# A change to a kernel

A Trainium2 kernel in raw Bass. Each change is traced through the code before it is run; then its result is given, and at the end why.

## The inputs

From the reference program:

~~~python
D_MODEL = 1024
BATCH = 1
SEQ = 512
DEPTH = 2
N_A_LAYERS = DEPTH // 2
N_B_LAYERS = DEPTH - N_A_LAYERS
Q_BLOCK = 128
NEG_INF = -1e30
NORM_EPS = 1e-6
NSA_HEADS = 16
NSA_GROUPS = 4
NSA_HPG = NSA_HEADS // NSA_GROUPS
NSA_DH = 64
CMP_BLOCK = 32
CMP_STRIDE = 16
CMP_HIDDEN = 256
SLC_BLOCK = 64
SLC_TOP = 16
WINDOW = 512
FORCE_SCORE = 1e4
NSA_IN_WIDTH = NSA_HEADS * NSA_DH + 6 * NSA_GROUPS * NSA_DH + 3 * NSA_HEADS
MLA_HEADS = 8
QK_NOPE = 128
QK_ROPE = 64
MLA_V = 128
Q_LORA = 384
KV_LORA = 256
ROPE_THETA = 10000.0
FFN_HIDDEN = -(-8 * D_MODEL // (3 * 256)) * 256
_gather_bg = jax.vmap(jax.vmap(lambda src, idx: src[idx]))
N_MIXERS = 2
N_GDN_LAYERS = (DEPTH + N_MIXERS - 1) // N_MIXERS
N_GLA_LAYERS = DEPTH // N_MIXERS
CHUNK = 64
CONV_K = 4
GDN_HEADS = 8
GDN_DK = 128
GDN_DV = 256
GDN_KEY = GDN_HEADS * GDN_DK
GDN_VAL = GDN_HEADS * GDN_DV
GDN_QKV = 2 * GDN_KEY + GDN_VAL
GDN_IN = GDN_QKV + GDN_VAL + 2 * GDN_HEADS
GLA_HEADS = 4
GLA_DK = 128
GLA_DV = 256
def setup_inputs(seed=0):
    out = dict(first_inputs(seed))
    for name, value in second_inputs(seed + 1).items():
        if name != "x":
            out[name + "_2"] = value
    return out
def setup_inputs(seed=0):
    import zlib
    import numpy as np
    out = dict(_drawn_inputs(seed))
    spreads = {}
    factors = {'a_attn_norm': 3.999,
     'a_q_norm': 8.0,
     'a_kcmp_norm': 8.0,
     'a_kslc_norm': 8.0,
     'a_kwin_norm': 8.0,
     'a_cmp_pos_k': 8.0,
     'a_cmp_pos_v': 5.612,
     'a_cmp_k_b1': 8.0,
     'a_cmp_v_b1': 8.0,
     'kv_norm': 8.0,
     'kv_c_norm': 8.0,
     'kv_k_norm': 8.0,
     'b_attn_norm': 8.0,
     'b_q_a_norm': 8.0,
     'b_q_norm': 8.0,
     'gdn_norm_w_2': 8.0,
     'gla_b_gk_2': 6.682,
     'gla_norm_w_2': 8.0}
    for name, (base, spread) in spreads.items():
        noise = np.random.default_rng([zlib.crc32(name.encode()), seed]).standard_normal(out[name].shape)
        drawn = base * np.exp(spread * noise) if base else spread * noise
        out[name] = jnp.asarray(drawn.astype(out[name].dtype))
    for name, factor in factors.items():
        out[name] = (out[name] * factor).astype(out[name].dtype)
    return out
~~~

## The kernel

This version passes the check below. Parts that the changes do not touch are left out, as marked.

~~~python
from contextlib import ExitStack
import numpy as np
import concourse.bass as bass
from concourse import mybir
P = 128
F32, F32R = mybir.dt.float32, mybir.dt.float32r
ALU = mybir.AluOpType
ACT = mybir.ActivationFunctionType
AX_X = mybir.AxisListType.X
T = 512
D = 1024
TT = T // P
DC = D // P
# ... lines 14 to 23 left out
FFN = 2816
FC = FFN // P
GDN_HEADS, GDN_DK, GDN_DV = 8, 128, 256
GLA_HEADS, GLA_DK, GLA_DV, GLA_RANK = 4, 128, 256, 16
NORM_EPS, LN_EPS, RMS_EPS, L2_EPS = 1e-6, 1e-5, 1e-6, 1e-6
# ... lines 29 to 71 left out
def build_in(nc, io, ctx):
# ... lines 73 to 80 left out
    def S(name):
        if name not in sems:
            sems[name] = nc.alloc_semaphore(name + half[0])
        return sems[name]
    xT = sb("xT", DC, T)
# ... lines 86 to 88 left out
    ident = sb("ident", P)
    ones = sb("ones", P)
    mean_of = sb("mean_of", P)
    var = sb("var", T)
# ... lines 93 to 102 left out
    ps = ctx.enter_context(nc.psum_tensor("ps", [P, 8, 512], F32))
# ... lines 104 to 128 left out
    def V(name, k=0, n=1):
        return vec[:, VEC[name][0] + k:VEC[name][0] + k + n]
# ... lines 131 to 147 left out
    mm = nc.tensor.matmul
    def high(out, src):
        return nc.vector.tensor_copy(out, src)
    def low(out, src, hi, engine=nc.vector):
# ... lines 152 to 157 left out
        mm(out, w_hi, x_hi, start=start, stop=False, skip_group_check=skip_group_check)
        mm(out, w_hi, x_lo, start=False, stop=False, skip_group_check=skip_group_check)
        return mm(out, w_lo, x_hi, start=False, stop=stop, skip_group_check=skip_group_check)
    def split_panel(dve, link, slot, i=0):
# ... lines 162 to 169 left out
    def token_sums(out, squares):
        for t in range(TT):
            for e, sq in enumerate(squares):
                last = mm(out[:, t:t + 1], sq[:, t * P:(t + 1) * P], ones[0:sq.shape[0], 0:1], start=e == 0, stop=e == len(squares) - 1)
        return last
# ... lines 175 to 177 left out
    NJ = CMP_BLOCK
# ... lines 179 to 246 left out
        before = [u for u in range(w) if TURNS[u][2] == TURNS[w][2]]
# ... lines 248 to 299 left out
    def sp_nsa(sp):
# ... lines 301 to 304 left out
        def x_chunk(c):
            sp.dma_start(xT[:, c, :], io["x"][:, c, :]).then_inc(S(f"x{c}_landed"), 16)
# ... lines 307 to 331 left out
    def pe_nsa(pe):
# ... lines 333 to 513 left out
        def values(v):
            pair, pieces = pair_step(v)
            bank = 6 + pair % 2
            if v % PAIR_STEPS == 0:
# ... lines 518 to 523 left out
                rows = slice(pair % 2 * 2 * NJ, (pair % 2 + 1) * 2 * NJ)
# ... lines 525 to 587 left out
    def act_nsa(act):
        def upper_x(c):
            act.wait_ge(S(f"x{c}_landed"), 16)
            nc.scalar.activation(h_hi[:, c, :], xT[:, c, :], ACT.Copy, scale=V("a_attn_norm", c)).then_inc(S("n_x_upper"), 1)
            nc.scalar.activation(n_squares[:, c, :], xT[:, c, :], ACT.Square).then_inc(S("n_x_square"), 1)
        def upper(p):
            slot, i = nsa_slot(p)
            act.wait_ge(landed[slot], (act_panels.done[slot] + i + 1) * 16)
            nc.scalar.copy(hi_ring[slot][:, :, :], ring[slot][:, :, :]).then_inc(S("n_upper"), 1)
# ... lines 597 to 609 left out
        def std(p):
# ... lines 611 to 613 left out
            nc.scalar.activation(at, at, ACT.Sqrt).then_inc(S("n_std"), 1)
        def save_keys(p, t):
            await_turned(act, (p, t))
            br = p - N_KSL
            nc.scalar.activation(kT[:, br * GROUPS:(br + 1) * GROUPS, tok(t)], ps[:, turn_bank((p, t)), :].rearrange("p (g n) -> p g n", g=GROUPS),
                                 ACT.Copy, scale=V(("kslc_norm", "kwin_norm")[br])).then_inc(S("n_read_a"), 1)
# ... lines 620 to 638 left out
        def save_pc(g):
            await_turned(act, ("pc", g))
            nc.scalar.copy(pcT[:, g, :], ps[:, turn_bank(("pc", g)), :]).then_inc(S("n_read_a"), 1)
# ... lines 642 to 645 left out
        nc.scalar.copy(flat2(gate_hi[:, :, :]), gate_w).then_inc(S("n_gate_upper"), 1)
# ... lines 647 to 649 left out
        nc.scalar.copy(gate_rows, ps[0:3 * HEADS, turn_bank("gate_rows"), :]).then_inc(S("n_read_a"), 1)
# ... lines 651 to 653 left out
        nc.scalar.activation(n_rstd, n_rstd, ACT.Sqrt).then_inc(S("n_rstd"), 1)
# ... lines 655 to 701 left out
        nc.scalar.activation(kc_sum, kc_sum, ACT.Sqrt).then_inc(S("n_kcmp_scalar"), 1)
# ... lines 703 to 722 left out
        def turned(v):
# ... lines 724 to 726 left out
            nc.scalar.copy(pT[v % 2][:, :, :], ps[:, 4:6, :]).then_inc(S("n_pT"), 1)
        def upper_out(n):
# ... lines 729 to 731 left out
            rows = slice(n % 4 * 4, n % 4 * 4 + 4)
            nc.scalar.copy(hi_ring[slot][:, rows, :], ring[slot][:, rows, :]).then_inc(S("n_upper"), 1)
        def upper_o(pair):
            act.wait_ge(S("n_valued"), (pair + 1) * PAIR_STEPS)
            nc.scalar.copy(h_hi[:, pair, :], ps[:, 6 + pair % 2, :]).then_inc(S("n_o_upper"), 1)
# ... lines 737 to 761 left out
    def dve_nsa(dve, link):
# ... lines 763 to 799 left out
        nc.vector.tensor_scalar(n_eps, x_sum, NORM_EPS / D, NORM_EPS * NORM_EPS, ALU.mult, ALU.add).then_inc(S("n_read_x"), 1)
        dve.wait_ge(S("n_read_x"), 1)
        nc.vector.tensor_scalar(n_rstd, x_sum, 1.0 / D, NORM_EPS, ALU.mult, ALU.add).then_inc(S("n_rvar"), 1)
        dve.wait_ge(S("n_rstd"), 1)
        nc.vector.reciprocal(n_r, n_rstd).then_inc(S("n_r"), 1)
# ... lines 805 to 843 left out
        def normed(p):
# ... lines 845 to 890 left out
        normed(N_KW)
# ... lines 892 to 894 left out
        normed(N_Q0)
# ... lines 896 to 902 left out
        nc.vector.tensor_scalar(kc_sum, kc_sum, 1.0 / DH, NORM_EPS, ALU.mult, ALU.add).then_inc(S("n_kcmp_vector"), 1)
        dve.wait_ge(S("n_kcmp_scalar"), 2)
        link(nc.vector.reciprocal(kc_sum, kc_sum))
# ... lines 906 to 908 left out
        for half in range(2):
            last = nc.vector.tensor_scalar(by_group(kbd)[:, :, half, :], ps[:, turn_bank("kcmp"), 0:P].rearrange("p (g j) -> p g j", g=GROUPS),
                                           V("kcmp_norm"), mask_k[:, half:half + 1], ALU.mult, ALU.mult)
# ... lines 912 to 918 left out
        normed(N_Q[1])
# ... lines 920 to 928 left out
        normed(N_Q[2])
# ... lines 930 to 951 left out
        def inverse_sums(v):
            dve.wait_ge(S("n_exp"), ops_before(v + 1))
            sums = psum[v % NB][:, 0:2 * len(pair_step(v)[1])]
            nc.vector.reciprocal(sums, sums).then_inc(S("n_inv"), 1)
# ... lines 956 to 965 left out
        def lower_out(n):
            slot, i = nsa_slot(N_OUT + n // 4)
            dve.wait_ge(S("n_upper"), uppers.index(N_OUT) + n + 1)
            rows = slice(n % 4 * 4, n % 4 * 4 + 4)
            low(lo_ring[slot][:, rows, :], ring[slot][:, rows, :], hi_ring[slot][:, rows, :]).then_inc(split[slot] if n % 4 == 3 else S("out_lower"), 1)
# ... lines 971 to 1013 left out
        dve_ffn_start(dve, link, "ffn0", "ffn_norm0", out_ready)
# ... lines 1015 to 1040 left out
    X11, X21, X22, U1, T2, T3, T4 = range(7)
# ... lines 1042 to 1057 left out
    ffn_x = {"ffn0": (late_x[0][1], late_x[1][1]), "ffn1": (upper_half[1], lower_half[1])}
    ffn_x = {f: [part.rearrange("p (k t) -> p k t", k=DC) for part in parts] for f, parts in ffn_x.items()}
    ffn_act = {"ffn0": tiles(late_x[0][0]) + tiles(late_x[1][0]), "ffn1": tiles(upper_half[0]) + tiles(lower_half[0])}
    ffn_act = {f: [six[:, n, :] for n in range(6)] + later for f, later in ffn_act.items()}
    low_of = {"ffn0": {X11: (ahead6, 0), U1: (ahead6, 1), X21: (ahead6, 2), X22: (ahead6, 3), T2: (upper_half, 0), T3: (upper_half, 1), T4: (upper_half, 2)},
              "ffn1": {X11: (all14, 8), U1: (all14, 9), X21: (all14, 10), X22: (all14, 11), T2: (all14, 0), T3: (all14, 1), T4: (all14, 2)}}
    high_of = {"ffn0": {X11: (ahead6, 4), X21: (ahead6, 5), X22: (lower_half, 0), U1: (lower_half, 1), T2: (lower_half, 2), T3: (lower_half, 3), T4: (upper_half, 3)},
               "ffn1": {X11: (all14, 12), X21: (all14, 13), X22: (all14, 3), U1: (all14, 4), T2: (all14, 5), T3: (all14, 6), T4: (all14, 7)}}
    x_plain = {f: [piece(*low_of[f][x])[0] for x in range(7)] for f in low_of}
    x_low = {f: [piece(*low_of[f][x])[1] for x in range(7)] for f in low_of}
    x_high = {f: [piece(*high_of[f][x])[1] for x in range(7)] for f in high_of}
    x_by_halves = {"ffn0": (ahead6[0], 0), "ffn1": (all14[0], 8)}
    def act_parts(f, n):
        hi, lo = [flat2(part[f][(X11, X21)[n // 2]]) for part in (x_high, x_low)]
        cols = slice(n % 2 * T, (n % 2 + 1) * T)
        return hi[:, cols], lo[:, cols]
# ... lines 1074 to 1079 stand in the diff
    GU_SLOTS = {"ffn0": (3, 0, 2), "ffn1": (0, 2, 3)}
    DOWN_SLOTS = {"ffn0": (0, 2, 3, 1), "ffn1": (2, 3, 0, 1)}
    GU_BANKS = [(0, 1), (2, 3), (4, 5)]
    Y_BANK, SUM_BANK = 6, 7
    def gu_slot(f, b):
        return GU_SLOTS[f][b % 3]
    def gu_count(f, slot):
# ... lines 1087 to 1097 left out
    def ffn_split(f, p):
        return sum(gu_slot(f, b) == down_slot(f, p) for b in range(PLAIN_PANELS)) + p // SLOTS
    def nth(b):
        return b - PLAIN_PANELS + 1
    SUM_ORDER = ("s1", "s3", "s2", "s4")
    def summed(name, b):
        return (b - PLAIN_PANELS) * len(SUM_ORDER) + SUM_ORDER.index(name) + 1
    HIGH_ORDER = ("m11", "m12", "m22", "s1", "s3", "s2", "s4")
    def raised(name, b):
        return (b - PLAIN_PANELS) * len(HIGH_ORDER) + HIGH_ORDER.index(name) + 1
    EARLY_LOWS, LATE_LOWS = ("m11", "s1", "m12"), ("s2", "s3", "s4", "m22")
    FIRST_LOWS = [(name, PLAIN_PANELS + later) for name, later in
                  (("m11", 0), ("m12", 0), ("s1", 0), ("s2", 0), ("m11", 1), ("m12", 1), ("s3", 0), ("s4", 0), ("s1", 1), ("m22", 0))]
    LOW_AT = {key: n + 1 for n, key in enumerate(FIRST_LOWS)}
    for panel in range(PLAIN_PANELS + 1, FC):
# ... lines 1113 to 1115 left out
            for name in EARLY_LOWS:
                LOW_AT[name, panel + 1] = len(LOW_AT) + 1
    PRODUCT_AT, OUT_AT, COMBINED_AT = {}, {}, {}
    for panel in range(PLAIN_PANELS - 1, FC):
        for table, names in [(PRODUCT_AT, (("p6", 0), ("p2", 1), ("p7", 0), ("p3", 0), ("p5", 1))), (OUT_AT, (("u2", 0), ("y", 1), ("p5", 1))),
                             (COMBINED_AT, (("c22", 0), ("c11", 1), ("c12", 0)))]:
# ... lines 1122 to 1128 stand in the diff
    FFN_DONE.update({f"top{n}": 16 * sum(b % 3 == n for b in range(PLAIN_PANELS, FC)) for n in range(3)})
    def after(f, name, n):
        return n + (FFN_DONE[name] if f == "ffn1" else 0)
    X_HIGH_ORDER = (X11, X21, X22, U1, T3, T2, T4)
    X_LOW_ORDER = (X11, X21, U1, T2, T3, X22, T4)
    def block_of(ring_part, slot, n):
        return flat2(ring_part[slot][:, :, :])[:, n * BLOCK_COLS:(n + 1) * BLOCK_COLS]
    def weights(f, name, b):
# ... lines 1137 to 1141 left out
        if (b - PLAIN_PANELS) % 2 == 0:
# ... lines 1143 to 1146 left out
    def sp_ffn(sp, f):
        src = io[f"{f}_gate_up_w"]
        for b in range(FC):
            slot, i = gu_slot(f, b), b // 3
            if b < PLAIN_PANELS:
# ... lines 1152 to 1154 left out
            if b < 2 * PLAIN_PANELS:
# ... lines 1156 to 1169 left out
    def act_ffn_start(act, f, gain):
        for c in range(DC):
            act.wait_ge(S("ffn_x_added"), after(f, "x_added", c + 1))
            nc.scalar.activation(ffn_x[f][0][:, c, :], xT[:, c, :], ACT.Copy, scale=V(gain, c)).then_inc(S("ffn_x_upper"), 1)
            if c >= 3:
                act.wait_ge(S("ffn_squares_added"), after(f, "squares_added", c - 2))
            nc.scalar.activation(ffn_square[c % 2] if c else ffn_total, xT[:, c, :], ACT.Square).then_inc(S("ffn_squared"), 1)
    def dve_ffn_start(dve, link, f, gain, out_ready):
        x_hi, x_lo = ffn_x[f]
        for n in range(DC + 1):
            if n < DC:
                out_ready(n)
                nc.vector.tensor_tensor(xT[:, n, :], xT[:, n, :], ps[:, n, :], ALU.add).then_inc(S("ffn_x_added"), 1)
            if n:
                c = n - 1
                dve.wait_ge(S("ffn_x_upper"), after(f, "x_upper", n))
                nc.vector.scalar_tensor_tensor(x_lo[:, c, :], xT[:, c, :], V(gain, c), x_hi[:, c, :].bitcast(F32), ALU.mult, ALU.subtract)\
                    .then_inc(S("ffn_x_split"), 1)
            if n >= 2:
                dve.wait_ge(S("ffn_squared"), after(f, "squared", n))
                if n > 2:
                    dve.wait_ge(S("ffn_squares_added"), after(f, "squares_added", n - 2))
                nc.vector.tensor_tensor(ffn_total, ffn_total, ffn_square[(n - 1) % 2], ALU.add).then_inc(S("ffn_squares_added"), 1)
            if n == 4:
                dve.wait_ge(S("ffn_x_added"), after(f, "x_added", 4))
                dve.sem_inc(S("ffn_pair_free"))
                dve.sem_inc(S("ffn_pair_free"))
            if n == 6:
                dve.wait_ge(S("ffn_x_added"), after(f, "x_added", 6))
# ... lines 1199 to 1201 left out
    def pe_ffn(pe, f):
        x_hi, x_lo = ffn_x[f]
        def plain(b):
            slot = gu_slot(f, b)
            w_hi, w_lo = split_ready(pe, slot, b // 3)
            pe.wait_ge(S("ffn_pair_free"), after(f, "pair_free", b + 1))
            for up in range(2):
                for k in range(DC):
                    if b == 0 and not up:
                        pe.wait_ge(S("ffn_x_split"), after(f, "x_split", k + 1))
                    last = mm3(ps[:, GU_BANKS[b][up], :], (w_hi[:, up * DC + k, :], w_lo[:, up * DC + k, :]), (x_hi[:, k, :], x_lo[:, k, :]), k == 0, k == DC - 1)
# ... lines 1213 to 1219 stand in the diff
            pe.wait_ge(S("ffn_low"), after(f, "low", LOW_AT[name, b]))
            if b == PLAIN_PANELS:
                pe.wait_ge(S("ffn_x_low"), after(f, "x_low", X_LOW_ORDER.index(x) + 1))
            for k in range(KQ):
                rows = slice(k * P, (k + 1) * P)
                last = mm3(ps[:, bank, 0:HT], (w_hi[:, rows], w_lo[:, rows]), (x_high[f][x][:, k, :], x_low[f][x][:, k, :]), begins and k == 0, k == KQ - 1,
                           skip_group_check=not begins)
            return last
        def first(b):
            pe.wait_ge(S("ffn_pair_free"), after(f, "pair_free", b + 1))
            product(b, "m11", X11, GU_BANKS[b % 3][0], True)
        def second(b):
            if nth(b) > 1:
                pe.wait_ge(S("ffn_moved_out"), after(f, "moved_out", OUT_AT["y", b - 1]))
            product(b, "m12", X21, Y_BANK, True).then_inc(S("ffn_product"), 1)
# ... lines 1235 to 1242 left out
        def third(b):
            pe.wait_ge(S("ffn_moved_out"), after(f, "moved_out", OUT_AT["p5", b]))
            product(b, "s4", X22, GU_BANKS[b % 3][1], False).then_inc(S("ffn_product"), 1)
# ... lines 1246 to 1272 left out
        for b in range(PLAIN_PANELS):
            plain(b)
        first(PLAIN_PANELS)
        second(PLAIN_PANELS)
        fifth(PLAIN_PANELS)
        for b in range(PLAIN_PANELS, FC - 1):
# ... lines 1279 to 1287 left out
        pe.wait_ge(S("ffn_pair_free"), after(f, "pair_free", PLAIN_PANELS + FC - 2))
        down_first(SUM_BANK, 2)
# ... lines 1290 to 1294 left out
        pe.wait_ge(S("ffn_pair_free"), after(f, "pair_free", PLAIN_PANELS + FC - 1))
# ... lines 1296 to 1299 left out
        pe.wait_ge(S("ffn_pair_free"), after(f, "pair_free", PLAIN_PANELS + FC))
# ... lines 1301 to 1307 left out
        for b in range(PLAIN_PANELS):
# ... lines 1309 to 1311 left out
    def act_ffn(act, f):
        def raise_x(x):
            if x in (X11, X21, X22):
                act.wait_ge(S("ffn_normed"), after(f, "normed", KQ if x == X11 else DC))
            else:
                act.wait_ge(S("ffn_x_summed"), after(f, "x_summed", (T3, U1, T2, T4).index(x) + 1))
            nc.scalar.activation(x_high[f][x], x_plain[f][x], ACT.Copy, scale=-1.0 if x == T2 else 1.0).then_inc(S("ffn_x_high"), 1)
        def raise_w(b, *names):
            for name in names:
# ... lines 1321 to 1324 left out
                else:
                    act.wait_ge(S("ffn_sum"), after(f, "sum", summed(name, b)))
                plain, _, hi = weights(f, name, b)
                nc.scalar.copy(hi, plain).then_inc(S("ffn_high"), 1)
        def silu(b):
            if b < PLAIN_PANELS:
                act.wait_ge(S("ffn_scaled"), after(f, "scaled", b + 1))
# ... lines 1332 to 1334 left out
        def u2_out(b):
            act.wait_ge(S("ffn_product"), after(f, "product", PRODUCT_AT["p6", b]))
            nc.scalar.copy(ffn_u2, ps[:, GU_BANKS[b % 3][0], 0:HT]).then_inc(S("ffn_moved_out"), 1)
        def y_out(b):
            act.wait_ge(S("ffn_product"), after(f, "product", PRODUCT_AT["p2", b]))
            if nth(b) > 1:
                act.wait_ge(S("ffn_combined"), after(f, "combined", COMBINED_AT["c11", b - 1]))
            nc.scalar.copy(ffn_y, ps[:, Y_BANK, 0:HT]).then_inc(S("ffn_moved_out"), 1)
        def p5_out(b):
            act.wait_ge(S("ffn_product"), after(f, "product", PRODUCT_AT["p5", b]))
            if nth(b) > 1:
# ... lines 1346 to 1358 stand in the diff
            raise_x(x)
        raise_w(b, "s1", "s3", "s2", "s4")
        silu(1)
        raise_w(b + 1, "m11", "m12")
        y_out(b)
        raise_w(b + 1, "m22", "s1", "s3", "s2")
# ... lines 1365 to 1367 left out
        for b in range(PLAIN_PANELS, FC):
# ... lines 1369 to 1375 left out
            silu(b)
            if b + 2 < FC:
                raise_w(b + 2, "s4")
            if b + 1 < FC:
                p5_out(b + 1)
        ffn_passed(f, act_panels)
# ... lines 1382 to 1397 stand in the diff
                dve.wait_ge(S("ffn_x_summed"), after(f, "x_summed", earlier))
            nc.vector.tensor_tensor(flat2(x_plain[f][out]), flat2(a), flat2(b), op).then_inc(S("ffn_x_summed"), 1)
        def lower_x(*pieces):
            for x in pieces:
                dve.wait_ge(S("ffn_x_high"), after(f, "x_high", X_HIGH_ORDER.index(x) + 1))
                out, plain, hi = [flat2(part[f][x]) for part in (x_low, x_plain, x_high)]
                if x == T2:
                    last = nc.vector.scalar_tensor_tensor(out, plain, -1.0, hi.bitcast(F32), ALU.mult, ALU.subtract)
                else:
                    last = low(out, plain, hi)
                last.then_inc(S("ffn_x_low"), 1)
        def gate_scaled(b):
# ... lines 1410 to 1415 stand in the diff
            link(nc.vector.tensor_tensor(ffn_silu[b % 2], ffn_silu[b % 2], var[:], ALU.mult))
            panel_done(dve, dve_panels, gu_slot(f, b), b // 3)
            nc.vector.scalar_tensor_tensor(ffn_act[f][b], ps[:, GU_BANKS[b][1], :], -1.0, ffn_silu[b % 2], ALU.mult, ALU.mult).then_inc(S("ffn_pair_free"), 1)
        def add_w(b, *names):
            plain = {name: weights(f, name, b)[0] for name in HIGH_ORDER}
            m21 = plain["s3"]
            for name in names:
                if name == "s1":
                    top_landed(dve, f, b)
                    bottom_landed(dve, dve_panels, f, b)
                    if b == PLAIN_PANELS:
# ... lines 1427 to 1432 left out
                elif name == "s2":
                    if nth(b) > 2:
                        dve.wait_ge(S("ffn_product"), after(f, "product", PRODUCT_AT["p6", b - 2]))
                    dve.wait_ge(S("ffn_sum"), after(f, "sum", summed("s1", b)))
                    last = nc.vector.tensor_tensor(plain["s2"], plain["s1"], plain["m11"], ALU.add)
                else:
                    if nth(b) > 2:
                        dve.wait_ge(S("ffn_product"), after(f, "product", PRODUCT_AT["p3", b - 2]))
                    dve.wait_ge(S("ffn_sum"), after(f, "sum", summed("s2", b)))
# ... lines 1442 to 1448 left out
        def c11(b):
            dve.wait_ge(S("ffn_pair_free"), after(f, "pair_free", PLAIN_PANELS + b - 1))
            dve.wait_ge(S("ffn_moved_out"), after(f, "moved_out", OUT_AT["y", b]))
            nc.vector.tensor_tensor(ffn_silu[b % 2][:, 0:HT], ps[:, GU_BANKS[b % 3][0], 0:HT], ffn_y, ALU.add).then_inc(S("ffn_combined"), 1)
        def c22(b):
            dve.wait_ge(S("ffn_pair_free"), after(f, "pair_free", PLAIN_PANELS + b))
# ... lines 1455 to 1473 left out
                last = high(act_parts(f, p % 2 * 2 + kk)[0], ffn_act[f][2 * p + kk])
            link(last)
            for kk in kks:
                hi, lo = act_parts(f, p % 2 * 2 + kk)
                low(lo, ffn_act[f][2 * p + kk], hi).then_inc(S("ffn_act_split"), 1)
        b = PLAIN_PANELS
# ... lines 1480 to 1490 stand in the diff
        add_w(b, "s2", "s4")
        gate_scaled(1)
        lower_x(X11)
        lower_w(b, "m11")
        plain_act(0)
        lower_x(X21)
# ... lines 1497 to 1501 left out
        gate_scaled(2)
# ... lines 1503 to 1510 left out
        lower_x(X22)
# ... lines 1512 to 1516 left out
        for b in range(PLAIN_PANELS, FC):
            if b == PLAIN_PANELS:
# ... lines 1519 to 1521 left out
            if b > PLAIN_PANELS:
# ... lines 1523 to 1527 left out
            if b > PLAIN_PANELS:
# ... lines 1529 to 1557 left out
    def dve_ffn_add(dve, f, n):
# ... lines 1559 to 1562 left out
        nc.vector.tensor_tensor(xT[:, n, :], xT[:, n, :], ps[:, n, :], ALU.subtract).then_inc(S("ffn_added"), 1)
# ... lines 1564 to 1610 left out
    def mla_pieces(p):
        if p < LAT_PANELS:
            for k in range(2):
                at = k * (LQ + LKV)
                yield slice(at, at + LQ), V("b_attn_norm", 2 * p + k)
                yield slice(at + LQ, at + LQ + LKV), V("kv_norm", 2 * p + k)
        elif p <= P_V:
            for k in range(KVC):
                yield slice(k * 1024, (k + 1) * 1024), V("kv_c_norm", k)
        else:
            for k in range(QLC):
                yield slice(k * T, (k + 1) * T), V("b_q_a_norm", k)
# ... lines 1623 to 1659 left out
    def pe_mla(pe):
# ... lines 1661 to 1681 left out
        def turn_kv(t):
            pe.wait_ge(S("m_zkv_out"), t + 1)
            for c in range(KVC):
                last = nc.tensor.transpose(ps[:, 2 * t + 1, c * P:(c + 1) * P], zst[:, t, LQ + c * P:LQ + (c + 1) * P], ident[:])
# ... lines 1686 to 1831 left out
    def act_mla(act):
# ... lines 1833 to 1839 left out
        def upper_x(c):
            act.wait_ge(S("ffn_added"), after("ffn0", "added", c + 1))
            nc.scalar.copy(h_hi[:, c, :], xT[:, c, :]).then_inc(S("m_x_upper"), 1)
# ... lines 1843 to 1852 left out
        for t in range(TT):
            act.wait_ge(S("m_zq"), t + 1)
            nc.scalar.copy(zst[:, t, 0:LQ], ps[:, 2 * t, 0:LQ]).then_inc(S("m_zq_out"), 1)
        for t in range(TT):
            act.wait_ge(S("m_kv_turned"), t + 1)
            nc.scalar.copy(h_hi[:, QLC:QLC + KVC, tokens(t)], ps[:, 2 * t + 1, 0:KV_LORA].rearrange("p (c n) -> p c n", c=KVC)).then_inc(S("m_kv_upper"), 1)
        def upper_q(t):
            act.wait_ge(S("m_q_turned"), t + 1)
            nc.scalar.copy(h_hi[:, 0:QLC, tokens(t)], ps[:, 2 * t, 0:LQ].rearrange("p (c n) -> p c n", c=QLC)).then_inc(S("m_q_upper"), 1)
# ... lines 1862 to 1866 left out
        nc.scalar.activation(lat_std[:, :, :], lat_std[:, :, :], ACT.Sqrt).then_inc(S("m_lat_std"), 1)
# ... lines 1868 to 1872 left out
        def key_std(j):
# ... lines 1874 to 1876 left out
            nc.scalar.activation(at, at, ACT.Sqrt).then_inc(S("m_k_std"), 1)
# ... lines 1878 to 1914 left out
        for n in range(Q_FIRST, UNITS_M):
# ... lines 1916 to 1918 left out
            nc.scalar.copy(staging[m % 4], ps[:, 2 * (n % TT) + 1, :]).then_inc(S("m_q_out"), 1)
# ... lines 1920 to 1932 left out
        def turned(v):
# ... lines 1934 to 1937 left out
            nc.scalar.copy(mpT[v % 2][:, :, 0:n], ps[:, 4:6, 0:n]).then_inc(S("m_pT"), 1)
        def upper_o(v):
            pair, t, n = m_step(v)
            act.wait_ge(S("m_valued"), v + 1)
            nc.scalar.copy(o_parts(pair)[0][:, :, tokens(t)], ps[:, 6 + v % 2, 0:SPAN].rearrange("p (h n) -> p h n", h=2)).then_inc(S("m_o_upper"), 1)
        def upper_out(n):
# ... lines 1944 to 1946 left out
            rows = slice(n % 4 * 4, n % 4 * 4 + 4)
            nc.scalar.copy(hi_ring[slot][:, rows, :], ring[slot][:, rows, :]).then_inc(S("m_out_upper"), 1)
# ... lines 1949 to 1958 left out
    def query_std(act, b):
        act.wait_ge(S("m_q_var"), b + 1)
        at = q_inv[:, :, b * TT:(b + 1) * TT]
        nc.scalar.activation(at, at, ACT.Sqrt).then_inc(S("m_q_std"), 1)
    def dve_mla_tail(dve, link):
# ... lines 1964 to 1970 left out
        def lower_x(c):
            dve.wait_ge(S("m_x_upper"), c + 1)
            low(h_lo[:, c, :], xT[:, c, :], h_hi[:, c, :]).then_inc(S("m_x_split"), 1)
        return lower, lower_x
    def dve_mla(dve, link, lower):
# ... lines 1976 to 2016 left out
        nc.vector.reciprocal(lat_inv[:, :, :], lat_std[:, :, :]).then_inc(S("m_lat_inv"), 1)
# ... lines 2018 to 2128 left out
        def lower_out(n):
            slot, i = mla_slot(P_OUT + n // 4)
            dve.wait_ge(S("m_out_upper"), n + 1)
            rows = slice(n % 4 * 4, n % 4 * 4 + 4)
            low(lo_ring[slot][:, rows, :], ring[slot][:, rows, :], hi_ring[slot][:, rows, :]).then_inc(split[slot] if n % 4 == 3 else S("out_lower"), 1)
# ... lines 2134 to 2160 left out
    def pool_mla(pool):
        for c in range(DC):
            pool.wait_ge(S("ffn_added"), after("ffn0", "added", c + 1))
            if c == 0:
                nc.gpsimd.tensor_tensor(x_squares, xT[:, 0, :], xT[:, 0, :], ALU.mult).then_inc(S("m_x_step"), 1)
                continue
            nc.gpsimd.tensor_tensor(x_square, xT[:, c, :], xT[:, c, :], ALU.mult).then_inc(S("m_x_step"), 1)
# ... lines 2168 to 2177 left out
    HALF = P // 2
# ... lines 2179 to 2201 left out
    halves = [slice(0, HALF), slice(HALF, P)]
# ... lines 2203 to 2254 left out
    def act_gdn_early(act):
        def upper(slot):
            act.wait_ge(landed[slot], (act_panels.done[slot] + 1) * 16)
            nc.scalar.copy(hi_ring[slot][:, :, :], ring[slot][:, :, :]).then_inc(S("g_early_upper"), 1)
        upper(2)
        for c in range(DC):
            act.wait_ge(S("ffn_added"), after("ffn1", "added", c + 1))
            nc.scalar.copy(h_hi[:, c, :], xT[:, c, :]).then_inc(S("g_x_upper"), 1)
        upper(3)
    def dve_gdn_early(dve, link):
        dve.wait_ge(S("g_early_upper"), 1)
        low(lo_ring[2][:, :, :], ring[2][:, :, :], hi_ring[2][:, :, :]).then_inc(split[2], 1)
        for c in range(DC + 1):
            if c < DC:
                dve_ffn_add(dve, "ffn1", c)
            if c:
                dve.wait_ge(S("g_x_upper"), c)
                low(h_lo[:, c - 1, :], xT[:, c - 1, :], h_hi[:, c - 1, :]).then_inc(S("ffn_x_split"), 1)
# ... lines 2273 to 2277 left out
    def pe_gdn_early(pe):
        w_hi, w_lo = split_ready(pe, 1, 0)
        pe.wait_ge(S("ffn_added"), after("ffn1", "added", PROJ_BANK + 1))
        for k in range(DC - 1):
            pe.wait_ge(S("ffn_x_split"), after("ffn1", "x_split", DC + k + 1))
# ... lines 2283 to 2296 left out
    def pe_gdn(pe):
# ... lines 2298 to 2342 left out
        def q_sums(h):
            pe.wait_ge(S("g_sq"), h + 1)
            token_sums(ps[:, 4, 0:TT], [q_sq]).then_inc(S("g_ss"), 1)
# ... lines 2346 to 2557 left out
        project(0, 2, 0, DC, first=True)
# ... lines 2559 to 2565 left out
        project(0, 3, 3, DC, first=True)
# ... lines 2567 to 2577 left out
    def act_gdn(act):
# ... lines 2579 to 2587 left out
        def upper(slot, h):
            act.wait_ge(landed[slot], (h + act_panels.done[slot] + 1) * 16)
            nc.scalar.copy(flat2(hi_ring[slot][:, :, :]), flat2(ring[slot][:, :, :])).then_inc(S(f"g_high{slot}"), 1)
        def scale_x():
            for c in range(DC):
                act.wait_ge(S("ln_centred"), c + 1)
                nc.scalar.activation(xT[:, c, :], xT[:, c, :], ACT.Copy, scale=DEEP_ALPHA).then_inc(S("g_xscaled"), 1)
# ... lines 2595 to 2606 left out
        def chain(i, h, first=False):
# ... lines 2608 to 2615 left out
            for l in range(1, LEVELS):
                act.wait_ge(S("g_xt"), i * (LEVELS - 1) + l)
                if l == 1:
                    b = XR_BANKS[l - 1][0]
                    nc.scalar.copy(in_pairs(R), ps[:, b:b + 2, 0:2 * P].rearrange("p a (t c) -> p a t c", t=2)[:, :, :, HALF:P]).then_inc(S("g_x"), 1)
                elif l < LEVELS - 2:
                    b = XR_BANKS[l - 1][0]
                    nc.scalar.copy(XR[:, :, :].rearrange("p (a t) c -> p a (t c)", a=2), ps[:, b:b + 2, 0:2 * P]).then_inc(S("g_x"), 1)
                elif l == LEVELS - 2:
                    nc.scalar.copy(in_pairs(X), by_quadrant(XR_BANKS[l - 1])).then_inc(S("g_x"), 1)
                else:
                    nc.scalar.copy(X1[:, :, :], ps[:, X1_BANK, 0:2 * HALF].rearrange("p (t c) -> p t c", t=2)).then_inc(S("g_x"), 1)
# ... lines 2628 to 2662 left out
            def root(a):
                act.wait_ge(S("g_ovar"), i + a + 1)
                nc.scalar.activation(o_rs[:, 2 * a:2 * a + 2], o_rs[:, 2 * a:2 * a + 2], ACT.Sqrt).then_inc(S("g_ostd"), 1)
            def y_upper(a):
                act.wait_ge(S("g_yT"), i + a + 1)
                for e in range(VC):
                    nc.scalar.activation(y_hi[:, e, a * 2 * P:(a + 1) * 2 * P], y_turned(e, a), ACT.Copy, scale=V("gdn_norm", e)).then_inc(S("g_yupper"), 1)
# ... lines 2670 to 2676 left out
            if h is None:
# ... lines 2678 to 2680 left out
                nc.scalar.activation(ln_b0_scaled, V("ln_b0", 0, DC), ACT.Copy, scale=DEEP_ALPHA).then_inc(S("ln0_bias_scaled"), 1)
                act.wait_ge(landed[1], (act_panels.done[1] + GH + 1) * 16)
                nc.scalar.copy(flat2(hi_ring[1][:, :, :]), flat2(ring[1][:, :, :])).then_inc(S("l_first_upper"), 1)
                return
            act.wait_ge(S("g_ovar"), i + 1)
            nc.scalar.activation(o_rs, o_rs, ACT.Sqrt).then_inc(S("g_ostd"), 1)
            act.wait_ge(S("g_yT"), i + 1)
            for e in range(VC):
                nc.scalar.activation(y_hi[:, e, :], ps[:, YT_BANK[e], :], ACT.Copy, scale=V("gdn_norm", e)).then_inc(S("g_yupper"), 1)
# ... lines 2690 to 2694 left out
        nc.scalar.copy(ba_rows, ps[0:BA_ROWS, 0, :]).then_inc(S("g_ba_saved"), 1)
# ... lines 2696 to 2698 left out
        nc.scalar.activation(exp_a[:, :], V("a_log", 0, GH), ACT.Exp).then_inc(S("g_ze"), 1)
# ... lines 2700 to 2714 left out
    def dve_gdn(dve, link):
# ... lines 2716 to 2772 left out
        def add(p, n, slot=GOUT, nth=None):
# ... lines 2774 to 2777 left out
            nc.vector.tensor_tensor(xT[:, n, :], xT[:, n, :], ps[:, PROJ_BANK + n % 2, :], ALU.add).then_inc(S("g_added"), 1)
        LAST_ADDS = (0, 2, 4, 5, 7, 8, 10, 12)
        def chain(i, p, h):
# ... lines 2781 to 2802 left out
            def out_split(a):
                cols = slice(a * 2 * P, (a + 1) * 2 * P)
                for e in range(VC):
                    dve.wait_ge(S("g_yupper"), i * VC + a * VC + e + 1)
                    nc.vector.scalar_tensor_tensor(y_lo[:, e, cols], y_turned(e, a), V("gdn_norm", e), y_hi[:, e, cols].bitcast(F32), ALU.mult, ALU.subtract)                        .then_inc(S("g_ysplit"), 1)
# ... lines 2808 to 2828 left out
            nc.vector.tensor_tensor(A[:, :, :], A[:, :, :], spread4(ident[:, :]), ALU.add).then_inc(S("g_q0"), 1)
# ... lines 2830 to 2947 left out
    def act_ln(act, j, bias, added, base, parts=None):
        for c in range(DC):
            act.wait_ge(S(added), base + c + 1)
            nc.scalar.activation(hT[:, c, :], xT[:, c, :], ACT.Square).then_inc(S("ln_squared"), 1)
        act.wait_ge(S("ln_var"), j + 1)
        nc.scalar.activation(ln_std, ln_std, ACT.Sqrt).then_inc(S("ln_std"), 1)
        for c in range(DC):
            act.wait_ge(S("ln_scaled"), j * DC + c + 1)
            if parts:
                nc.scalar.activation(h_hi[:, c, :], xT[:, c, :], ACT.Identity, bias=V(bias, c)).then_inc(S(parts), 1)
            else:
                nc.scalar.activation(xT[:, c, :], xT[:, c, :], ACT.Identity, bias=V(bias, c)).then_inc(S("ln_done"), 1)
# ... lines 2960 to 2981 left out
    def act_out_means(act, slot):
        for e in range(2):
            rows = slice(e * DC, (e + 1) * DC)
            nc.scalar.activation(hi_ring[slot][:, rows, :], ring[slot][:, rows, :], ACT.Copy, scale=-1.0 / D, accum_out=ln_out_mean[:, e:e + 1]).then_inc(S("ln_out_mean"), 1)
    def act_mean(act, j, bank):
        act.wait_ge(S("ln_mean"), j + 1)
        nc.scalar.copy(ln_total, ps[:, bank, :]).then_inc(S("ln_mean_saved"), 1)
    def pool_total(pool, j):
        for n in range(1, DC):
            if n == 1:
                nc.gpsimd.tensor_tensor(ln_total, xT[:, 0, :], xT[:, 1, :], ALU.add).then_inc(S("ln_total"), 1)
            else:
                pool.wait_ge(S("ln_total"), j * (DC - 1) + n - 1)
                nc.gpsimd.tensor_tensor(ln_total, ln_total, xT[:, n, :], ALU.add).then_inc(S("ln_total"), 1)
    def act_out_upper(act, j, slot, done):
        for e in range(2):
            rows = slice(e * DC, (e + 1) * DC)
            act.wait_ge(S("ln_out_mean"), j * 2 + e + 1)
            nc.scalar.activation(hi_ring[slot][:, rows, :], ring[slot][:, rows, :], ACT.Identity, bias=ln_out_mean[:, e:e + 1]).then_inc(S(done), 1)
    def dve_out_lower(rows, e, slot):
        return nc.vector.scalar_tensor_tensor(lo_ring[slot][:, rows, :], ring[slot][:, rows, :], ln_out_mean[:, e:e + 1], hi_ring[slot][:, rows, :].bitcast(F32), ALU.add, ALU.subtract)
    def dve_ln_centre(dve, j, c):
        dve.wait_ge(S("ln_mean_saved"), j + 1)
        nc.vector.tensor_tensor(xT[:, c, :], xT[:, c, :], ln_total, ALU.subtract).then_inc(S("ln_centred"), 1)
# ... lines 3006 to 3012 left out
    def dve_ln(dve, j, gain, bias=None, parts=None, meanwhile=None):
# ... lines 3014 to 3018 left out
        nc.vector.reciprocal(ln_std, ln_std).then_inc(S("ln_rstd"), 1)
        dve.wait_ge(S("ln_spread"), j + 1)
        LAG = 1
        for c in range(DC + LAG):
            if c < DC:
                nc.vector.scalar_tensor_tensor(xT[:, c, :], xT[:, c, :], V(gain, c), ps[:, LN_SPREAD, :], ALU.mult, ALU.mult).then_inc(S("ln_scaled"), 1)
# ... lines 3025 to 3146 left out
        def by_tokens(slot, h, t, bank=PROJ_BANK, k0=0, k1=DC):
# ... lines 3148 to 3313 left out
    def act_gla(act):
# ... lines 3315 to 3319 left out
        def save_k(h):
            panel_done(act, act_panels, 1, h)
            nc.scalar.copy(l_kn, ps[:, PROJ_BANK + 1, :]).then_inc(S("l_qk"), 1)
        def upper(slot, h):
            act.wait_ge(landed[slot], (h + act_panels.done[slot] + 1) * 16)
            nc.scalar.copy(flat2(hi_ring[slot][:, :, :]), flat2(ring[slot][:, :, :])).then_inc(S(f"l_high{slot}"), 1)
# ... lines 3326 to 3333 left out
        def save_v(h, pair):
# ... lines 3335 to 3338 left out
            nc.scalar.copy(l_v[:, 2 * pair:2 * pair + 2, :], ps[:, PROJ_BANK + pair, :].rearrange("p (t e) -> p t e", t=2)).then_inc(S("l_v"), 1)
# ... lines 3340 to 3356 left out
        def chain(i, h):
# ... lines 3358 to 3396 left out
            nc.scalar.copy(l_A[halves[0], :, halves[1]], ps[halves[0], LEVEL_BANK[6], 0:TT * HALF].rearrange("p (t c) -> p t c", t=TT)).then_inc(S("l_cross"), 1)
# ... lines 3398 to 3400 left out
            nc.scalar.copy(l_kdT[:, :, :], ps[:, 7, :].rearrange("p (t d) -> p t d", t=TT)).then_inc(S("l_kdT"), 1)
# ... lines 3402 to 3406 left out
            for t in range(TT):
                act.wait_ge(S("l_o"), i * TT + t + 1)
                nc.scalar.activation(l_y[:, t, :], last_out(t) if h is None else l_out(t), ACT.Square, accum_out=l_ss[:, t:t + 1]).then_inc(S("l_osum"), 1)
                if h is None and t % 2:
                    act.wait_ge(S("l_ovar"), i + t // 2 + 1)
                    nc.scalar.activation(l_rs[:, t - 1:t + 1], l_rs[:, t - 1:t + 1], ACT.Sqrt).then_inc(S("l_ostd"), 1)
            if h is None:
                for a in range(2):
                    act.wait_ge(S("l_yT"), i + a + 1)
                    for e in range(VC):
                        nc.scalar.activation(l_yhi[:, e, a * 2 * P:(a + 1) * 2 * P], turned(e, a), ACT.Copy, scale=V("gla_norm", e)).then_inc(S("l_yupper"), 1)
                return
            act.wait_ge(S("l_ovar"), i + 1)
            nc.scalar.activation(l_rs, l_rs, ACT.Sqrt).then_inc(S("l_ostd"), 1)
# ... lines 3421 to 3424 left out
            for e in range(VC):
                nc.scalar.activation(l_yhi[:, e, :], ps[:, TURNED[e], :], ACT.Copy, scale=V("gla_norm", e)).then_inc(S("l_yupper"), 1)
# ... lines 3427 to 3435 left out
        for c in range(DC):
            nc.scalar.activation(xT[:, c, :], xT[:, c, :], ACT.Identity, scale=DEEP_ALPHA, bias=ln_b0_scaled[:, c:c + 1]).then_inc(S("l_xscaled"), 1)
        act.wait_ge(S("l_low"), 1)
        nc.scalar.copy(lowT_hi[0:2 * GLA_RANK, :], ps[0:2 * GLA_RANK, 7, :]).then_inc(S("l_lowT"), 1)
# ... lines 3440 to 3454 left out
    def dve_gla(dve, link):
# ... lines 3456 to 3475 left out
        def exponent(i, l):
# ... lines 3477 to 3481 left out
            nc.vector.tensor_tensor(pairs(l_exp[l % 2]), pairs(l_b), mid.broadcast_to([P, T >> (l + 1), 2 << l]), ALU.subtract).then_inc(S("l_ex"), 1)
# ... lines 3483 to 3490 left out
        def add(p, n):
# ... lines 3492 to 3495 left out
            nc.vector.tensor_tensor(xT[:, n, :], xT[:, n, :], ps[:, PROJ_BANK + n % 2, :], ALU.add).then_inc(S("l_added"), 1)
# ... lines 3497 to 3666 left out
    with nc.Block() as block:
# ... lines 3668 to 3675 left out
        def _(act):
            act.dma_start(vec[:, :], io["vec"]).then_inc(S("vec_landed"), 16)
            act.dma_start(ident[:, :], io["c_ident"]).then_inc(S("const_landed"), 16)
# ... lines 3679 to 3688 left out
        def _(dve):
            link = Steps(dve, S("dve_step"))
            nc.vector.memset(mean_of[:, :], 1.0 / D)
            nc.vector.memset(ones[:, :], 1.0).then_inc(S("ones_set"), 1)
# ... lines 3693 to 3797 left out
    before = p[:, None] <= p[None, :]
# ... lines 3799 to 3811 left out
def pack(a):
# ... lines 3813 to 3825 left out
    for l in range(2):
        gu, down = a["ffn_w_gate_up"][l], a["ffn_w_down"][l]
        gate, up = [proj_panels(np.ascontiguousarray(m)).reshape(-1, P, 2, DC * P) for m in (gu[:, :FFN], gu[:, FFN:])]
        gate, up = [m.transpose(0, 2, 1, 3).reshape(FC, P, DC * P) for m in (gate, up)]
# ... lines 3830 to 3867 left out
    up = np.concatenate([twice(a["gla_w_gk_up_2"][0], 0), np.zeros((P - 2 * GLA_RANK, 512), np.float32)])
# ... lines 3869 to 3898 left out
~~~

## The check

Each version is built for the chip and then run in the instruction-level simulator with its race detector on. The run must end, and the outputs must be finite and agree with the reference within bounds. A version can fail by a data race, a semaphore race, a deadlock, NaN or inf, wrong values, a read of memory that it has not written, or a refusal by the build. The simulator fills memory that was never written with NaN and refuses most reads of bytes that still belong to an earlier tile.

## Change 1, to the kernel above

~~~diff
--- before.py
+++ after.py
@@ -1074,6 +1074,8 @@
     def first_parts(f):
         return first_hi, late_sums[1][:, 0, :]
     ffn_total, ffn_square = six[:, 1, :], [six[:, 2 + n, :] for n in range(2)]
+    ffn_rstd = ffn_square[0][:, 0:TT]
+    SPREAD_AT = 1
     FFN_DOWN = FC // 2
     PLAIN_PANELS = 3
     SUMS_SLOT = 1
@@ -1122,7 +1124,7 @@
             for name, ahead in names:
                 if PLAIN_PANELS <= panel + ahead < FC:
                     table[name, panel + ahead] = len(table) + 1
-    FFN_DONE = {"x_added": DC, "x_upper": DC, "squared": DC, "squares_added": DC - 1, "x_split": DC, "var": 1, "std": 1, "summed": 1, "scaled": PLAIN_PANELS,
+    FFN_DONE = {"x_added": DC, "x_upper": DC, "squared": DC, "squares_added": DC - 1, "x_split": DC, "var": 1, "std": 1, "summed": 1, "rstd": 1, "spread": 1, "rows": 1, "scaled": PLAIN_PANELS,
                 "silu": FC, "gate": PLAIN_PANELS, "pair_free": PLAIN_PANELS + FC, "act_split": FC, "down": DC - 1, "added": DC,
                 "third_high": 1, "normed": DC, "x_summed": 4, "x_high": 7, "x_low": 7, "sum": (FC - PLAIN_PANELS) * len(SUM_ORDER),
                 "high": (FC - PLAIN_PANELS) * len(HIGH_ORDER), "low": len(LOW_AT), "product": len(PRODUCT_AT), "moved_out": len(OUT_AT), "combined": len(COMBINED_AT)}
@@ -1213,7 +1215,12 @@
                     if b == 0 and not up and k == KQ:
                         pe.wait_ge(S("ffn_x_added"), after(f, "x_added", DC))
                         pe.wait_ge(S("ffn_squares_added"), after(f, "squares_added", DC - 1))
-                        mm(ps[:, SUM_BANK, :], ones[:], ffn_total, start=True, stop=True).then_inc(S("ffn_summed"), 1)
+                        token_sums(ps[:, SUM_BANK, 0:TT], [ffn_total]).then_inc(S("ffn_summed"), 1)
+                    if b == 0 and up and k == SPREAD_AT:
+                        pe.wait_ge(S("ffn_rstd"), after(f, "rstd", 1))
+                        for t in range(TT):
+                            spread = nc.tensor.transpose(ps[:, SUM_BANK, t * P:(t + 1) * P], ffn_rstd[:, t:t + 1].broadcast_to([P, P]), ident[:])
+                        spread.then_inc(S("ffn_spread"), 1)
                 last.then_inc(used[slot] if up else S("ffn_gate"), 1)
         def product(b, name, x, bank, begins):
             _, w_lo, w_hi = weights(f, name, b)
@@ -1346,13 +1353,16 @@
                 act.wait_ge(S("ffn_combined"), after(f, "combined", COMBINED_AT["c22", b - 1]))
             nc.scalar.copy(ffn_p5, ps[:, GU_BANKS[b % 3][1], 0:HT]).then_inc(S("ffn_moved_out"), 1)
         act.wait_ge(S("ffn_var"), after(f, "var", 1))
-        nc.scalar.activation(var[:], var[:], ACT.Sqrt).then_inc(S("ffn_std"), 1)
+        nc.scalar.activation(ffn_rstd, ffn_rstd, ACT.Sqrt).then_inc(S("ffn_std"), 1)
         third = gu_slot(f, 2)
         act.wait_ge(landed[third], (act_panels.done[third] + 1) * 16)
         nc.scalar.copy(hi_ring[third][:, :, :], ring[third][:, :, :]).then_inc(S("ffn_third_high"), 1)
         b = PLAIN_PANELS
-        for x in (X11, X21, X22):
-            raise_x(x)
+        raise_x(X11)
+        act.wait_ge(S("ffn_normed"), after(f, "normed", DC))
+        nc.scalar.copy(var[:], ps[:, SUM_BANK, :]).then_inc(S("ffn_rows"), 1)
+        raise_x(X21)
+        raise_x(X22)
         raise_w(b, "m11", "m12", "m22")
         silu(0)
         for x in (U1, T3, T2, T4):
@@ -1382,16 +1392,17 @@
     def dve_ffn(dve, link, f, ahead=False):
         def scale():
             dve.wait_ge(S("ffn_summed"), after(f, "summed", 1))
-            nc.vector.tensor_scalar(var[:], ps[:, SUM_BANK, :], 1.0 / D, NORM_EPS, ALU.mult, ALU.add).then_inc(S("ffn_var"), 1)
+            nc.vector.tensor_scalar(ffn_rstd, ps[:, SUM_BANK, 0:TT], 1.0 / D, NORM_EPS, ALU.mult, ALU.add).then_inc(S("ffn_var"), 1)
             dve.wait_ge(S("ffn_std"), after(f, "std", 1))
-            link(nc.vector.reciprocal(var[:], var[:]))
+            nc.vector.reciprocal(ffn_rstd, ffn_rstd).then_inc(S("ffn_rstd"), 1)
+            dve.wait_ge(S("ffn_spread"), after(f, "spread", 1))
         def halves(a):
             return a.rearrange("p (h t) -> p h t", h=2)
         def norm(c):
             whole, at = x_by_halves[f]
             by_piece = whole[:, at * KQ * HT:(at + 4) * KQ * HT].rearrange("p (a k t) -> p a k t", a=4, k=KQ)
             out = by_piece[:, 0:2, c, :] if c < KQ else by_piece[:, 2:4, c - KQ, :]
-            nc.vector.scalar_tensor_tensor(out, halves(xT[:, c, :]), V(("ffn_norm0", "ffn_norm1")[f == "ffn1"], c), halves(var[:]), ALU.mult, ALU.mult)\
+            nc.vector.scalar_tensor_tensor(out, halves(xT[:, c, :]), V(("ffn_norm0", "ffn_norm1")[f == "ffn1"], c), halves(ps[:, SUM_BANK, :]), ALU.mult, ALU.mult)\
                 .then_inc(S("ffn_normed"), 1)
         def x_sum(out, a, b, op, earlier):
             if earlier:
@@ -1410,6 +1421,8 @@
             if b >= 2:
                 dve.wait_ge(S("ffn_pair_free"), after(f, "pair_free", PLAIN_PANELS + b - 1))
             dve.wait_ge(S("ffn_gate"), after(f, "gate", b + 1))
+            if b == 0:
+                dve.wait_ge(S("ffn_rows"), after(f, "rows", 1))
             nc.vector.tensor_tensor(ffn_silu[b % 2], ps[:, GU_BANKS[b][0], :], var[:], ALU.mult).then_inc(S("ffn_scaled"), 1)
         def plain_act(b):
             dve.wait_ge(S("ffn_silu"), after(f, "silu", b + 1))
@@ -1480,11 +1493,11 @@
         scale()
         for c in range(DC):
             norm(c)
-        gate_scaled(0)
         dve.wait_ge(S("ffn_normed"), after(f, "normed", DC))
         xs = x_plain[f]
         x_sum(T3, xs[X22], xs[U1], ALU.subtract, 0)
         x_sum(U1, xs[X11], xs[U1], ALU.subtract, 0)
+        gate_scaled(0)
         x_sum(T2, xs[X22], xs[U1], ALU.add, 2)
         add_w(b, "s1", "s3")
         x_sum(T4, xs[T2], xs[X21], ALU.subtract, 3)
~~~

### Trace

1. The hunks in order.
- Names: `ffn_rstd` is `six[:, 2, 0:4]` and `SPREAD_AT = 1`.
- `FFN_DONE` gains `rstd`, `spread` and `rows`, each 1.
- PE: the all-ones matmul into bank 7 becomes `token_sums` into columns 0:4. In the up half of panel 0, four transposes fill bank 7.
- ACT: Sqrt works on `ffn_rstd`. After X11 is raised and `normed` reaches DC, bank 7 is copied to `var`.
- DVE `scale`: works on [128, 4], increments `ffn_rstd` and waits for `ffn_spread`. `norm` reads bank 7 in place of `var`.
- DVE `gate_scaled`: panel 0 waits for `ffn_rows`.
- DVE order: `gate_scaled(0)` moves behind two `x_sum` calls.

2. Shapes and values of the sums. For t = 0..3, `token_sums` uses `sq[:, t*P:(t+1)*P]` as the [128,128] stationary operand and `ones[0:128, 0:1]` as the moving one, so the output is [128,1] in column t. Partition j of column t holds the sum for token 128t+j. Each t is a single matmul with start and stop. Does the start at t=1 spoil column 0? The Trainium skill's PSUM page says that start clears the written bits of the bank, not the data, and nothing accumulates further into column 0. The four values stay.

3. The spread. `ffn_rstd[:, t:t+1].broadcast_to([P, P])` has in[j, i] = rstd[j, t]. The transpose gives out[i, j] = rstd[j, t], written at columns 128t+j. For t=0 these are columns 0:128, for t=3 columns 384:512. All 512 columns on 128 partitions are written, so no stale column is read. The layout equals that of the old `var`. The output is fp32 in PSUM, the source is in SBUF, and the output is 2 KiB in one bank. A zero step in the free dimension is an ordinary step, with partitions still coming from dim 0. The dtype of `six` is left out, but `ffn_total` from it already fed an fp32 matmul beside `ones`.

4. Are the bytes of `ffn_rstd` free? ACT writes `ffn_square[c % 2]`: c=2, 4, 6 land in `six[:, 2]`. DVE reads c=6 at n=7 and increments `squares_added`. PE waits for `squares_added` = 7 before the sums, and DVE waits for `ffn_summed` before its first write of `ffn_rstd`. The c=6 read is covered by that chain. The next user is `ffn_act[f][2]`, which is `six[:, 2]`, written by `plain_act(2)` well after `dve.wait_ge(S("ffn_spread"), ...)`. Both directions are ordered. `ffn_total` at `six[:, 1]` is next written by `plain_act(1)`, behind `ffn_summed`.

5. The small chain. DVE reads bank 7 and writes `ffn_rstd` (+`ffn_var`). ACT waits for that, takes Sqrt in place (+`ffn_std`). DVE waits, takes the reciprocal (+`ffn_rstd`). PE waits for `after(f, "rstd", 1)`, transposes, and increments `ffn_spread` on the last one. Does a transpose into bank 7 meet the DVE read there? The read completed before `ffn_var`, two links earlier. Does waiting only for the last transpose suffice? The TensorE page says matmuls start and complete in program order, and a transpose is a matmul. It suffices.

6. Placement in the PE loop. The new block stands after `last = mm3(...)` in the k loop, runs at up=1, k=1, and assigns `spread`, not `last`. The later `last.then_inc(used[slot] ...)` therefore still attaches to the k=7 matmul. The open groups are in bank 1 (bank 0 is closed), so starts in bank 7 clear none of their bits. Could PE block for ever there? DVE needs only `ffn_summed`, issued at up=0, k=KQ, and ACT's Sqrt needs only `ffn_var`. Neither needs the rest of the up half.

7. `norm`. For c=0..7, in0 is xT in SBUF and in1 is `ps[:, 7, :]`: one PSUM tensor input, the pointer scalar in SBUF, the output in SBUF. That is legal. `halves` gives [128, 2, 256] on both inputs. PE is in banks 0..5 meanwhile. Can ACT meet DVE in bank 7? ACT waits for `normed` = DC, meaning all eight reads are complete. The `x_sum` instructions that may run beside the copy touch SBUF only.

8. `var`. Writer: `nc.scalar.copy(var[:], ps[:, SUM_BANK, :])` (+`ffn_rows`). Readers: `gate_scaled(0)`, waiting for rows 1 (2 in ffn1); `gate_scaled(1)`, `gate_scaled(2)` and the multiply in `plain_act`, all later on the DVE queue and so behind that wait. Write after read in ffn1: the ffn0 readers ended before DVE's `ffn_normed` increments, because the VectorE queue is strict FIFO and the multiply is followed by `link`. ACT's wait for `normed` covers them. Earlier users of `var` that DVE had to be behind are inherited through the same semaphore.

9. Who next writes bank 7? `down_first(SUM_BANK, 2)` stands behind `pair_free` = PLAIN_PANELS+FC-2. The printed products use `GU_BANKS` and `Y_BANK`. Even `first(3)` waits for `pair_free` = 4: two early increments plus `plain_act(0)` and `plain_act(1)`, whose gates follow `ffn_rows`. Any product is therefore after the ACT copy. The left-out product lines are issued later on the same queue.

10. Cycles through the moved gate. DVE `gate_scaled(0)` now needs ACT to have done Sqrt, the third panel's copy and X11. Those need `ffn_var`, the landed load of panel 2, and `normed` 4 and 8. All DVE increments precede the gate. Panel 2's load is ahead of panel 3's in the `sp` loop; its slot waits in lines 1152 to 1154 are left out, but the three plain panels take three different slots, so it needs no plain panel released. ACT's `silu(0)` waits for `scaled` 1, and nothing between rows and `silu(0)` was added. `raise_w` names only m11, m12 and m22, not sums that DVE makes after the gate. No cycle shows.

11. The reorder. T3 = X22 - U1 and then U1 = X11 - U1 run in the old order; T2 still waits for `x_summed` 2. The gate behind T3 and U1 reads bank 0 and `var` and writes `ffn_silu[0]`, which neither sum names. `raise_x(T3)` counts are unchanged: T3 1, U1 2, T2 3, T4 4.

12. Semaphore counts. Each new name is incremented once per FFN; `after` gives 1, then 2. The string keys match. One incrementing instruction feeds each. Three more names, times any suffix, count towards the semaphore total, which is left out and cannot be formed.

13. Weighing. No fault was found in values, order, banks or initialisation. The riskiest new access is the ACT copy of bank 7 beside DVE's reads of it, closed by `act.wait_ge(S("ffn_normed"), after(f, "normed", DC))`. What remains is the semaphore total and a builder rule on a zero-step transpose input, neither shown to fail. The forecast is a pass.

Verdict before the run: it passes the check (chance of passing: 88 in 100).

### Result

The version passed the check.

## Why change 1 passed

A near version failed with a data race:

~~~text
PsumBankConflict: PSUM bank conflict (core 0): Activation READ(ps) and the earlier DVE READ(ps) both use PSUM bank 7, partitions 0-31, and nothing orders them: the earlier instruction is DVE instruction #586 and engine Activation is only synchronized with DVE instructions through #578.
[cut]
~~~

From that version to this one:

~~~diff
--- before.py
+++ after.py
@@ -1355,12 +1355,13 @@
         act.wait_ge(S("ffn_var"), after(f, "var", 1))
         nc.scalar.activation(ffn_rstd, ffn_rstd, ACT.Sqrt).then_inc(S("ffn_std"), 1)
-        act.wait_ge(S("ffn_spread"), after(f, "spread", 1))
-        nc.scalar.copy(var[:], ps[:, SUM_BANK, :]).then_inc(S("ffn_rows"), 1)
         third = gu_slot(f, 2)
         act.wait_ge(landed[third], (act_panels.done[third] + 1) * 16)
         nc.scalar.copy(hi_ring[third][:, :, :], ring[third][:, :, :]).then_inc(S("ffn_third_high"), 1)
         b = PLAIN_PANELS
-        for x in (X11, X21, X22):
-            raise_x(x)
+        raise_x(X11)
+        act.wait_ge(S("ffn_normed"), after(f, "normed", DC))
+        nc.scalar.copy(var[:], ps[:, SUM_BANK, :]).then_inc(S("ffn_rows"), 1)
+        raise_x(X21)
+        raise_x(X22)
         raise_w(b, "m11", "m12", "m22")
         silu(0)
@@ -1493,9 +1494,9 @@
         for c in range(DC):
             norm(c)
-        gate_scaled(0)
         dve.wait_ge(S("ffn_normed"), after(f, "normed", DC))
         xs = x_plain[f]
         x_sum(T3, xs[X22], xs[U1], ALU.subtract, 0)
         x_sum(U1, xs[X11], xs[U1], ALU.subtract, 0)
+        gate_scaled(0)
         x_sum(T2, xs[X22], xs[U1], ALU.add, 2)
         add_w(b, "s1", "s3")
~~~

The weak place is bank 7. Once PE has spread the inverse deviations there, two engines read it: DVE in eight `norm(c)` calls through `halves(ps[:, SUM_BANK, :])`, and ACT in `nc.scalar.copy(var[:], ps[:, SUM_BANK, :])`.

The near version let ACT copy right after `act.wait_ge(S("ffn_spread"), after(f, "spread", 1))`. DVE's `scale()` waits for the same increment, so both engines were released together. The message names an Activation read and a DVE read of bank 7 with nothing ordering them: DVE instruction #586, with ACT synchronized only through #578. The pair is likely that copy and one of the `norm` reads.

The rule, in the message and in the Trainium skill's PSUM page, is that two engines may not access one bank and quadrant at once, reads against reads included.

The passing version waits with `act.wait_ge(S("ffn_normed"), after(f, "normed", DC))`. DVE increments that semaphore only from `norm`, so 8 (16 in ffn1) means that every DVE read of the bank is complete. `gate_scaled(0)` then waits for `ffn_rows` before it reads `var`. Moving it behind two `x_sum` calls gives DVE work during the copy; the printed waits would order the data without that move. The simulator's pass settles nothing about the chip.

The trace in hindsight. The forecast was right. Step 7 decided it: ACT's wait for `normed` = DC puts all eight DVE reads before the copy; step 8 closed `var` with `ffn_rows`.

Step 9 is false in "two early increments plus `plain_act(0)` and `plain_act(1)`". `FFN_DONE` gives `pair_free` as PLAIN_PANELS + FC = 25. With one increment for each of the 22 panels, three are early, so the value 4 is those three plus `plain_act(0)` alone. Its conclusion holds, since `plain_act(0)` follows `gate_scaled(0)`.

Steps 9 and 10 touched left-out lines, the remaining products and the slot waits in `sp_ffn`. The pass settles the doubts about the semaphore total and the zero-step transpose input as far as the build and the simulator go.

To carry over. When a row that was copied to SBUF is instead read straight from PSUM by one engine while another engine copies the same bank, check that the reads and the copy are ordered, as here by a completion count of all the first engine's reads. Both engines waiting for the same producer does not order them with each other.
